# A change to a kernel

A Trainium2 kernel in raw Bass. Each change is traced through the code before it is run; then its result is given, and at the end why.

## The inputs

From the reference program:

~~~python
D_MODEL = 1024
BATCH = 1
SEQ = 256
DEPTH = 2
N_BRANCH = 4
MIX_W = D_MODEL // N_BRANCH
HEAD_DIM = 64
CONV_A_K = 31
NA_HEADS = MIX_W // HEAD_DIM
NA_ROWS = 8
NA_COLS = 16
GRID_W = 64
DIL_HEADS = MIX_W // HEAD_DIM
DIL_PAIRS = ((128, 1), (512, 4), (2048, 16))
SWA_Q_HEADS = MIX_W // HEAD_DIM
SWA_KV_HEADS = SWA_Q_HEADS // 2
SWA_WINDOW = 128
Q_BLOCK = 128
ROPE_THETA = 500000.0
ROPE_DIMS = HEAD_DIM // 4
D_FF = 2816
FFN_CONV_K = 3
EPS = 1e-6
NEG_INF = -1e30
IN_SIZES = (
    N_BRANCH * D_MODEL,
    2 * MIX_W,
    3 * NA_HEADS * HEAD_DIM,
    3 * DIL_HEADS * HEAD_DIM,
    SWA_Q_HEADS * HEAD_DIM,
    2 * SWA_KV_HEADS * HEAD_DIM,
)
N_IN = sum(IN_SIZES)
IN_SPLITS = [int(s) for s in np.cumsum(IN_SIZES)[:-1]]
CTX_LEN = 256
N_MOD = 9
D_MIX = 1024
F_GROUPS = 4
F_GROUP_DIM = 64
F_W = F_GROUPS * F_GROUP_DIM
CONV_HEADS = 4
CONV_HEAD_DIM = 64
CONV_W = CONV_HEADS * CONV_HEAD_DIM
CONV_K = 3
MLA_HEADS = 8
QK_NOPE = 64
QK_ROPE = 32
V_DIM = 64
OFF_F = 0
def setup_inputs(seed=0):
    out = dict(first_inputs(seed))
    for name, value in second_inputs(seed + 1).items():
        if name != "x":
            out[name + "_2"] = value
    return out
def setup_inputs(seed=0):
    import zlib
    import numpy as np
    out = dict(_drawn_inputs(seed))
    spreads = {}
    factors = {'g_mix': 3.826,
     'gate_b': 8.0,
     'a_conv_b': 5.487,
     'a_ln_g': 4.441,
     'a_ln_b': 8.0,
     'na_qn': 8.0,
     'na_kn': 8.0,
     'na_rpb': 3.624,
     'dil_qn': 8.0,
     'dil_kn': 8.0,
     'swa_qn': 8.0,
     'swa_kn': 8.0,
     'swa_sink': 8.0,
     'g_ffn': 2.687,
     'ffn_conv_b': 5.36,
     'ctx_2': 5.291,
     'ffn1_norm_2': 8.0,
     'mix_norm_2': 7.998,
     'q_norm_2': 64.0,
     'w_uq_2': 2.941,
     'kv_norm_2': 64.0,
     'ffn2_norm_2': 64.0,
     'final_norm_2': 8.162}
    for name, (base, spread) in spreads.items():
        noise = np.random.default_rng([zlib.crc32(name.encode()), seed]).standard_normal(out[name].shape)
        drawn = base * np.exp(spread * noise) if base else spread * noise
        out[name] = __import__('jax').numpy.asarray(drawn.astype(out[name].dtype))
    for name, factor in factors.items():
        out[name] = (out[name] * factor).astype(out[name].dtype)
    return out
~~~

## The kernel

This version passes the check below. Parts that the changes do not touch are left out, as marked.

~~~python
from contextlib import ExitStack
import numpy as np
import concourse.bass as bass
from concourse import mybir
ALU = mybir.AluOpType
ACT = mybir.ActivationFunctionType
F32 = mybir.dt.float32
F32R = mybir.dt.float32r
AX_X = mybir.AxisListType.X
P = 128
DEPTH = 2
D = 1024
DC = D // P
SEQ = 256
# ... lines 15 to 19 left out
GRID_W = 64
NA_ROWS, NA_COLS = 8, 16
RPB_R, RPB_C = 2 * NA_ROWS - 1, 2 * NA_COLS - 1
# ... lines 23 to 31 left out
MOD_UNITS = N_MOD * D // 256
# ... lines 33 to 37 left out
PAIR_MODS = ((1,) * 12, (1, 1, 1, 1, 1, 1, 0, 0))
TAPS = (3, 3, 1, 0, 3, 0, 0, 0)
SLOT_TAPS = ((1, 1, 1), (2, 1, 0, 0), (4, 1, 0, 2), (4, 1, 1, 2))
BRANCH_ORDER = (1, 2, 0, 3)
UNIT = 2048
# ... lines 43 to 48 stand in the diff
    t["ident"] = np.eye(P)
    t["ones"] = np.ones((P, P))
    t["heads"] = np.kron(np.eye(2), np.ones((DH, DH)))
    pos = np.arange(SEQ)
    inv = np.float32(500000.0) ** (-np.arange(0, 16, 2, dtype=np.float32) / np.float32(16))
    ang = (pos.astype(np.float32)[:, None] * inv[None, :].astype(np.float32)).astype(np.float32).astype(np.float64)
    cos, sin, rot = np.ones((DH, SEQ)), np.zeros((DH, SEQ)), np.zeros((DH, DH))
# ... lines 56 to 77 left out
        for half in range(2):
# ... lines 79 to 94 left out
SHARED = ("ident", "ones", "heads")
# ... lines 96 to 101 left out
        self.el = int(np.prod(shape))
# ... lines 103 to 106 left out
def plan_stream(A):
    ph = []
# ... lines 109 to 112 left out
    def cols(w, at0, step, width):
# ... lines 114 to 176 left out
        p.g, p.landed = [None] * p.n, [None] * p.n
# ... lines 178 to 182 left out
        p.after = q
# ... lines 184 to 240 left out
def build(nc, A, out, tables, where):
    phases, mod_phases, order = plan_stream(A)
    by_name = {p.name: p for p in phases}
    rows, column = [], {}
    def param(key, ap):
        column[key] = sum(r.shape[0] for r in rows)
# ... lines 247 to 266 left out
    param("final", vec(A["final_norm_2"]))
    n_rows = sum(r.shape[0] for r in rows)
    row_blocks = -(-n_rows // P)
    pieces = []
    r0 = 0
    for r in rows:
        done, n = 0, r.shape[0]
        while done < n:
            b, p0 = divmod(r0 + done, P)
            take = min(n - done, P - p0)
            if r.shape[1] == DH:
                pieces += [(b, p0, take, 0, DH, r), (b, p0, take, DH, P, r)]
            else:
# ... lines 280 to 285 stand in the diff
        def psum(name, shape):
            return ctx.enter_context(nc.psum_tensor(name, shape, F32))
        def sb_in(scope):
            return lambda name, shape, dt=F32: scope.enter_context(nc.sbuf_tensor(name, shape, dt))
# ... lines 290 to 293 left out
        def lead(behind):
            return [P, (behind - sum(held[1:])) % 512 // 4 or 128]
        raw = sb("raw", [P, RAW, UNIT])
        whi = sb("whi", [P, 2, UNIT], F32R)
        wlo = sb("wlo", [P, 2, UNIT], F32R)
        x = sb("x", [P, DC, SEQ])
        sq = sb("sq", [P, 2, 512])
        root = sb("root", [P, 512])
        rstd = sb("rstd", [P, 512])
# ... lines 303 to 305 left out
        par = sb("par", [P, row_blocks * P])
# ... lines 307 to 311 left out
        mods = sb("mods", [P, DEPTH, N_MOD * DC, 2])
        mod_gs = sb("mod_gs", [P, DEPTH, 3, DC, 2])
        mod_gates = sb("mod_gates", [P, DEPTH, 3, DC, 2])
        esink = sb("esink", [P, 2, 4])
        sink = sb("sink", [P, DEPTH, 4])
# ... lines 317 to 320 left out
        def tab(tile, names, name):
            first = where[names[0]][0]
            a, n = where[name]
            return tile[:, a - first:a - first + n]
# ... lines 325 to 331 stand in the diff
            h1_hi = q("h1_hi", [P, DC, SEQ], F32R)
            h1_lo = q("h1_lo", [P, DC, SEQ], F32R)
            with ExitStack() as s:
                q = sb_in(s)
# ... lines 336 to 339 left out
                v1 = q("v1", [P, 2, 640])
                pr1 = q("pr1", [P, 2, 512])
                prt1 = q("prt1", [P, 2, 512])
                y1 = q("y1", [P, 2, SEQ])
# ... lines 344 to 349 stand in the diff
                a1_lo = q("a1_lo", [P, FC, SEQ], F32R)
                cg = q("cg", [P, 2, SEQ])
                cu = q("cu", [P, 2, SEQ])
                sg1 = q("sg1", [P, 2, SEQ])
                af1 = q("af1", [P, 2, SEQ])
                cstage = q("cstage", [P, 2, D])
# ... lines 356 to 390 left out
        stat = psum("stat", [P, 512])
        op_ = psum("op", [P, 512])
        acc, sp_, (ptp, rotp) = ([b[:, i * 512:(i + 1) * 512] for i in range(2)] for b in (acc2, sp2, turns))
        ident = tab(shared, SHARED, "ident")
        ones = tab(shared, SHARED, "ones")
        heads = tab(shared, SHARED, "heads")
        def pcol(key, c=0):
            a = column[key]
            return par[:, a + c:a + c + 1]
        def pcol_at(key, off, j, i):
            if i is None:
                return pcol(key, off + j)
            return par[:, bass.ds(i * 4 + (column[key] + off + j), 1)]
        s_raw = [sem(f"s_raw{r}") for r in range(RAW)]
        s_hi = sem("s_hi")
        s_lo = sem("s_lo")
        s_half = sem("s_half")
        s_acc = sem("s_acc")
# ... lines 409 to 416 stand in the diff
        s_turned = sem("s_turned")
        s_sq = sem("s_sq")
        s_sum = sem("s_sum")
        s_flat = sem("s_flat")
# ... lines 421 to 481 left out
        def f32(ap):
            return ap.bitcast(F32)
        def resid(c, seg):
            return (x, xc)[seg][:, c, :]
        def norm_x(nseg, gain, hi, lo, bias=None, gain_of=None, split=False):
            def g(c, seg):
                return gain_of(c, seg) if gain_of else pcol(gain, c)
            return dict(chunks=[[(resid(c, s), s * SEQ, SEQ) for s in range(nseg)] for c in range(DC)],
                        width=nseg * SEQ, mat=ones, scale=1.0 / D,
                        jobs=[(resid(c, s), s * SEQ, SEQ, g(c, s), bias(c, s) if bias else None,
                               hi[:, c, s * SEQ:(s + 1) * SEQ], lo[:, c, s * SEQ:(s + 1) * SEQ])
                             for c, s in ([(c, s) for s in range(nseg) for c in range(DC)] if split else
                                          [(c, s) for c in range(DC) for s in range(nseg)])])
# ... lines 495 to 531 left out
        def pairs_block2(last):
# ... lines 533 to 544 left out
                            scores=[[score(2 * i + e, seg * SEQ + P * t, seg * SEQ, 512 // len(tiles)) for t in tiles]
                                    for e in range(2)],
                            v=[[v2[:, 2 * seg + kt, VD * (2 * i + e):VD * (2 * i + e) + VD] for kt in range(512 // w)]
                               for e in range(2)],
                            w=w, hi=h2_hi[:, 4 + i, q0:q0 + w], lo=h2_lo[:, 4 + i, q0:q0 + w]))
# ... lines 550 to 556 stand in the diff
        def rope2_done(l, k):
            return 4 * DEPTH + 2 * l + k + 1
        def c2_done(l):
            return sum(2 * (1 if m == DEPTH - 1 else 2) for m in range(l + 1))
        plain_total = 8 * DEPTH + DC
        def norm_mod(l, i, nseg):
            return norm_x(nseg, None, h2_hi, h2_lo,
                          bias=lambda c, s: mods[:, l, 3 * i * DC + c, s:s + 1],
                          gain_of=lambda c, s: mod_gs[:, l, i, c, s:s + 1], split=l == DEPTH - 1 and i == 1)
# ... lines 566 to 568 left out
        def bank_of(ph, j, m, ring=2):
# ... lines 570 to 589 left out
        def _(sp):
            def load(ph, j, g, unit):
                dst = raw[:, g % RAW, 0:ph.el]
                dst = dst.rearrange("p (c n) -> p c n", c=ph.shape[0])
                for where_to, src in ph.parts:
                    sp.dma_start(where_to(dst), src(unit)).then_inc(s_raw[g % RAW], 16)
            def slot_free(g):
                if g < RAW:
                    return
                p, j = order[g - RAW]
                if p.split:
# ... lines 601 to 606 stand in the diff
                if head == 0 and ph.n > 2 * RAW:
                    for p, j in (order[g - RAW] for g in ph.g[0:RAW]):
                        if not p.split:
# ... lines 610 to 615 stand in the diff
                            mod = mod_phases[l]
                            slot_free(mod.g[u])
                            load(mod, u, mod.g[u], u)
                    else:
                        sp.wait_ge(s_lo, sp.snap(i * 4 + (ph.s0 + j - RAW + 1)))
                        load(ph, j, ph.g[j], sp.snap(i * 4 + j))
            sp.wait_ge(s_turned, turned_total)
            sp.dma_start(out[0].rearrange("(t p) d -> p t d", p=P), ostage[:, :, :]).then_inc(s_out, 16)
            sp.wait_ge(s_out, 16)
        @block.gpsimd
# ... lines 626 to 636 stand in the diff
                if l:
                    pool.wait_ge(s_ya, l)
                    pool.wait_ge(s_peak, 6 * (l - 1) + 2)
                pool.memset(u1[:, :, 0:CONV_PAD], 0.0).then_inc(s_pad1, 1)
                pool.memset(u1[:, :, CONV_PAD + SEQ:], 0.0).then_inc(s_pad1, 1)
                base = A["na_rpb"][l]
                for half in range(2):
                    for t in range(2):
                        for h in range(4):
                            r = 2 * t + half
                            off = base.offset + h * RPB_R * RPB_C + (NA_ROWS - 1 - r) * RPB_C + NA_COLS - 1
                            src = bass.AP(tensor=base.tensor, offset=off - (GRID_W - 1), ap=[[1, GRID_W], [RPB_C, 4], [1, GRID_W]])
                            dst = rpb[half * GRID_W:(half + 1) * GRID_W, h, t * 256:(t + 1) * 256]
                            pool.dma_start(dst.rearrange("p (a c) -> p a c", c=GRID_W), src).then_inc(s_rpb, 16)
                ph = by_name[f"1.{l}.branch"]
                base = DC * BRANCH_ORDER[0]
                for j in range(1, BRANCHES - 1):
                    more = DC * BRANCH_ORDER[j]
                    for m in range(0, DC, 4):
# ... lines 656 to 658 left out
                        pool.tensor_tensor(gates[:, base + m:base + m + 4, :], gates[:, base + m:base + m + 4, :],
                                           gates[:, more + m:more + m + 4, :], ALU.add).then_inc(s_mix, 1)
                pool.wait_ge(s_mix, 12 * l + 4)
                more = DC * BRANCH_ORDER[-1]
                for m in range(DC):
                    pool.wait_ge(s_accfree, ph.t0 + DC * (BRANCHES - 1) + m + 1)
                    pool.tensor_tensor(gates[:, base + m, :], gates[:, base + m, :], gates[:, more + m, :],
                                       ALU.add).then_inc(s_mix, 1)
            pool.wait_ge(s_accfree, by_name[f"1.{DEPTH - 1}.up"].t0)
            pool.dma_start(cstage[:, :, :], A["ctx_2"][0].rearrange("(t p) d -> p t d", p=P)).then_inc(s_cx, 16)
# ... lines 669 to 675 left out
        def _(pe):
            n = Count()
            def turn(blocks):
                k = n("turn", 1)
                if k > 2:
                    pe.wait_ge(s_turned, k - 2)
                for b, src in enumerate(blocks):
                    r = src.shape[0]
                    ins = pe.transpose((ptp, op_)[k % 2][:, b * P:b * P + r], src, ident[0:r, 0:r])
                ins.then_inc(s_turn, 1)
            def norm(spec):
                if len(spec["chunks"]) == DC:
                    w_ = spec["width"]
                    pe.wait_ge(s_sum, n("sum", DC - 1))
                    if n("norm"):
                        pe.wait_ge(s_flat, n("norm"))
                    if n("mod"):
                        pe.wait_ge(s_modout, n("mod"))
                    pe.matmul(stat[:, 0:w_], spec["mat"], rstd[:, 0:w_], start=True, stop=False)
                    pe.wait_ge(s_sq, n("sq", sum(len(parts) for parts in spec["chunks"])))
                    pe.matmul(stat[:, 0:w_], spec["mat"], sq[:, n("sum") % 2, 0:w_], start=False, stop=True)\
                      .then_inc(s_sum, 1)
                    n("sum", 1)
                    n("norm", 1)
                    return
                for c, parts in enumerate(spec["chunks"]):
                    k = n("sq", len(parts))
                    pe.wait_ge(s_sq, k)
                    if c == 0 and n("norm"):
                        pe.wait_ge(s_flat, n("norm"))
                    if c == 0 and n("mod"):
                        pe.wait_ge(s_modout, n("mod"))
                    pe.matmul(stat[:, 0:spec["width"]], spec["mat"], sq[:, n("sum") % 2, 0:spec["width"]],
                              start=(c == 0), stop=(c == len(spec["chunks"]) - 1)).then_inc(s_sum, 1)
                    n("sum", 1)
                n("norm", 1)
            def unit(name, j, i, hi, lo, width, weights, c0=0, ring=2):
                ph = by_name[name]
                s = ph.s0 + j
                pe.wait_ge(s_lo, at(ph.s0 + 1, j, i))
# ... lines 716 to 734 left out
            def first_units(name, hi, lo, width, fresh):
# ... lines 736 to 738 left out
                for step in range(DC + lag):
                    if step < DC:
                        pe.wait_ge(s_hl, n("hl", fresh))
                    for e, k in ((0, step), (1, step - lag)):
                        if not 0 <= k < DC:
                            continue
                        if k == 0:
                            pe.wait_ge(s_lo, ph.s0 + e + 1)
                        for m in range(2):
                            bank = bank_of(ph, e, m, 4)[:, 0:width]
                            cols = slice(k * 256 + m * P, k * 256 + m * P + P)
# ... lines 750 to 755 left out
            def down(name, hi, lo, width, c0, alo0):
                ph = by_name[name]
                for j in range(DC):
                    s, t = ph.s0 + j, ph.t0 + j
                    pe.wait_ge(s_lo, s + 1)
# ... lines 761 to 770 left out
            def values(t, hi, lo, c0, nk, tok, wcols, slot, width):
# ... lines 772 to 774 left out
                cols = slice(tok * P, tok * P + P)
# ... lines 776 to 791 left out
            def head_turn(a):
                b = n("job") + a
                pe.wait_ge(s_prob, b + 1)
                pe.wait_ge(s_pts, b) if b else pe.wait_ge(s_turned, n("turn"))
# ... lines 796 to 818 left out
            def rotate(l, p):
                pe.wait_ge(s_plain, 8 * l + p + 1)
                bank, w = rotp if p == 2 else op_, 512 if p < 5 else 256
                if p == 3:
                    pe.wait_ge(s_turned, n("turn"))
# ... lines 824 to 860 left out
            def mod_unit(l, u):
                k = n("mod", 1) - 1
                g = mod_phases[l].g[u]
                pe.wait_ge(s_raw[g % RAW], mod_phases[l].landed[u])
# ... lines 865 to 868 left out
                for c in range(DC):
                    w = raw[:, g % RAW, c * 256:(c + 1) * 256].rearrange("p (m q i) -> p m q i", m=2, q=4)
# ... lines 871 to 874 left out
            def gap_mods(name):
                pe.wait_ge(s_flat, n("norm"))
                for lu in SITES["gap", name]:
                    mod_unit(*lu)
# ... lines 879 to 896 stand in the diff
                    if name == "nav":
                        norm(norm_heads(l, 0))
                    if name == "dilq":
                        norm(norm_heads(l, 1))
                        flip(l, 0)
                        flip(l, 1)
                    if name == "dilv":
                        norm(norm_heads(l, 2))
                        flip(l, 2)
                        flip(l, 3)
                    if name == "swq":
                        norm(norm_heads(l, 3))
                        rotate(l, 2)
                    if name in ("nav", "dilv"):
                        pe.wait_ge(s_lo, ph.s0 + 1)
# ... lines 912 to 919 left out
                pe.wait_ge(s_lo, ph.s0 + 1)
                pe.wait_ge(s_accfree, ph.t0 - 1)
                for k in range(DC):
                    bank, cols = acc[ph.t0 % 2][:, 0:SEQ], slice(k * 256, k * 256 + P)
# ... lines 924 to 943 left out
                pe.wait_ge(s_flat, n("norm"))
                for lu in SITES["slot", l, 0]:
                    mod_unit(*lu)
                for k in range(1, len(pairs)):
# ... lines 948 to 962 left out
                    if late:
                        pe.wait_ge(s_flat, n("norm"))
# ... lines 965 to 990 left out
                pe.wait_ge(s_lo, ph.s0 + 1)
                pe.wait_ge(s_accfree, ph.t0 - 2)
                for k in range(DC):
                    pe.wait_ge(s_mixlo, DC * l + k + 1)
                    for m in range(2):
                        cols = slice(k * 256 + m * P, k * 256 + m * P + P)
# ... lines 997 to 1018 left out
            for l in range(DEPTH):
# ... lines 1020 to 1049 left out
                for seg in range(1 if last else 2):
                    f = n("four")
                    if seg == 0:
                        pe.wait_ge(s_exp, n("job"))
                        pe.wait_ge(s_pts, n("job"))
                        pe.wait_ge(s_turned, n("turn"))
# ... lines 1056 to 1084 left out
                pe.wait_ge(s_lo, ph.s0 + 1)
# ... lines 1086 to 1111 left out
                pe.wait_ge(s_flat, n("norm"))
# ... lines 1113 to 1129 left out
            norm(norm_final())
            pe.wait_ge(s_plain, plain_total)
            pe.wait_ge(s_pts, n("job"))
            pe.wait_ge(s_olo, n("job"))
            for t in range(2):
                for c in range(0, DC, 4):
                    turn([fin[:, c + e, t * P:(t + 1) * P] for e in range(4)])
# ... lines 1137 to 1146 stand in the diff
                ph = by_name[name]
                to, e = next_unit(ph, j)
                if to is None:
                    return
                s, el, slot = ph.s0 + j + 1, to.el, to.g[e] % RAW
                act.wait_ge(s_raw[slot], at(to.landed[e], 0, i, 4 * ph.loads))
                if s >= 2:
                    act.wait_ge(s_acc, at(ph.t0, j, i, ph.tiles))
                copy(whi[:, s % 2, 0:el], raw[:, slot, 0:el]).then_inc(s_hi, 1)
            def turned(dst):
                k = n("turn", 1)
                act.wait_ge(s_turn, k)
                src = (ptp, op_)[k % 2]
                w = int(np.prod(dst.shape[1:]))
                src = src[:, 0:w]
                if len(dst.shape) == 3:
                    src = src.rearrange("p (a b) -> p a b", a=dst.shape[1])
                copy(dst, src).then_inc(s_turned, 1)
# ... lines 1165 to 1169 left out
            def round_second(ph, part):
                s, slot, half = ph.s0 + 1, ph.g[1] % RAW, ph.el // 2
                cols = slice(part * half, part * half + half)
                if part == 0:
                    act.wait_ge(s_raw[slot], ph.landed[1])
                    if s >= 2:
                        act.wait_ge(s_acc, ph.t0)
                copy(whi[:, s % 2, cols], raw[:, slot, cols]).then_inc((s_half, s_hi)[part], 1)
            def square(spec, c):
                k = n("sum", 1)
                if k > 2:
                    act.wait_ge(s_sum, k - 2)
                for src, lo_, w in spec["chunks"][c]:
                    act.activation(sq[:, (k - 1) % 2, lo_:lo_ + w], src, ACT.Square).then_inc(s_sq, 1)
# ... lines 1184 to 1188 left out
            def load_sqrt():
                act.activation(warm[:, :], eps[:, :], ACT.Sqrt)
            def last_square(spec, ph):
                round_second(ph, 0)
                act.wait_ge(s_accfree, ph.t0)
                square(spec, DC - 1)
                round_second(ph, 1)
                take_root(spec)
            def take_root(spec):
                k = n("norm", 1)
                w_ = spec["width"]
                if k == 1:
                    act.wait_ge(s_eps, 1)
                else:
                    act.wait_ge(s_rstd, k - 1)
                act.wait_ge(s_flat, k)
                act.activation(few[:, 0:w_ // 32], root[:, 0:w_].rearrange("p (b r) -> p b r", r=32)[:, :, 0],
                               ACT.Sqrt, bias=eps[:, 0:1], scale=spec["scale"]).then_inc(s_root, 1)
# ... lines 1207 to 1225 left out
            def round_norm(spec):
                for src, lo_, w, g_, b_, hi, lo in spec["jobs"]:
# ... lines 1228 to 1232 left out
                    if b_ is None:
                        copy(hi, v).then_inc(s_hh, 1)
                    else:
                        act.activation(hi, v, ACT.Identity, bias=b_).then_inc(s_hh, 1)
            def tile_out(t, dst, w, **kw):
                act.wait_ge(s_acc, t + 1)
                src = acc[t % 2][:, 0:w]
# ... lines 1240 to 1257 left out
            def head_turned(a):
# ... lines 1259 to 1262 left out
                copy(prt1[:, :, :], turns[:, :].rearrange("p (e k) -> p e k", e=2)).then_inc(s_pts, 1)
            def head_hi(a, job):
                b = n("job") + a
                act.wait_ge(s_o, b + 1)
                copy(job["hi"], op_[:, 0:SEQ]).then_inc(s_ohi, 1)
# ... lines 1268 to 1281 left out
            def pair_turned(a, job):
                b = n("job") + a
                act.wait_ge(s_pt, b + 1)
                if b >= 2:
                    act.wait_ge(s_o, b - 1)
                copy(prt2[:, b % 2, :, :], turns[:, :].rearrange("p (e k) -> p e k", e=2)).then_inc(s_pts, 1)
            def pair_hi(a, job):
# ... lines 1289 to 1305 stand in the diff
                ph = by_name[nm + "glu"]
                round_next(nm + "glu", 1, None)
                act.wait_ge(s_pad1, 2 * (l + 1))
                for m in range(2):
                    tile_out(ph.t0 + m, u1[:, m, CONV_PAD:CONV_PAD + SEQ], SEQ, scale=0.5).then_inc(s_accfree, 1)
                for m in range(2):
# ... lines 1312 to 1317 stand in the diff
                        a = column[key]
                        act.activation(cond[:, :, s:s + 1], par[:, a:a + DC].rearrange("p (c a) -> p c a", a=1),
                                       ACT.Silu).then_inc(s_cond, 1)
                pairs = pairs_block1(l)
                for q_, name in enumerate(("naq", "nak", "nav", "dilq", "dilk", "dilv", "swq", "swkv")):
                    round_next(nm + name, 0, None)
                    ph = by_name[nm + name]
                    for p, behind in ((0, "nav"), (1, "dilq"), (2, "dilv"), (3, "swq")):
                        if name == behind:
                            take_root(norm_heads(l, p))
# ... lines 1328 to 1343 left out
                def gate_out(gate):
                    ph = by_name[nm + "gates"]
                    for m in range(2):
                        t = ph.t0 + 2 * gate + m
                        act.wait_ge(s_acc, t + 1)
                        act.activation(gates[:, 2 * gate + m, :], acc[t % 2][:, 0:SEQ], ACT.Tanh, scale=0.5,
                                       bias=pcol(("gate_b", l), 2 * gate + m)).then_inc(s_accfree, 1)
# ... lines 1351 to 1383 left out
                copy(br_hi[:, 0:2, :], y1[:, :, :], scale=0.5).then_inc(s_yhi, 1)
# ... lines 1385 to 1387 left out
                for c in range(DC):
                    act.wait_ge(s_mix, 12 * l + 5 + c)
                    copy(h1_hi[:, c, :], gates[:, DC * BRANCH_ORDER[0] + c, :], scale=0.5).then_inc(s_mixhi, 1)
# ... lines 1391 to 1396 left out
                for j, i in steps(act, FC, 2):
# ... lines 1398 to 1401 left out
                    if j >= 2:
                        act.wait_ge(s_af, at(FC * l - 1, j, i))
                        dst = a1_hi[:, j - 2, :] if i is None else a1_hi[:, bass.ds(i * 4 + (j - 2), 1), :].rearrange("p a t -> p (a t)")
                        copy(dst, af1[:, j % 2, :]).then_inc(s_ahi, 1)
# ... lines 1406 to 1408 left out
                    for half, dst in enumerate((cg, cu)):
                        act.activation(dst[:, j % 2, :], bank_of(ph, j, half, 4)[:, 0:SEQ], ACT.Identity, scale=wcol(1, half, j, i),
                                       bias=pcol_at(("ffn_conv_b", l), half * FC, j, i)).then_inc(s_cen, 1)
# ... lines 1412 to 1414 left out
                for j in (FC, FC + 1):
                    act.wait_ge(s_af, FC * l + j - 1)
                    copy(a1_hi[:, j - 2, :], af1[:, j % 2, :]).then_inc(s_ahi, 1)
# ... lines 1418 to 1424 left out
                if l == DEPTH - 1:
                    act.wait_ge(s_turned, n("turn"))
# ... lines 1427 to 1432 left out
            for l in range(DEPTH):
# ... lines 1434 to 1465 left out
                for j in range(4):
# ... lines 1467 to 1469 left out
                    for m in range(2):
                        act.wait_ge(s_acc, ph.t0 + 2 * j + m + 1)
                        bank = bank_of(ph, j, m, 4)[:, 0:T]
                        if j == 2:
                            copy(u2[:, m, 0:nseg, 1:1 + SEQ], bank.rearrange("p (s t) -> p s t", s=nseg)).then_inc(s_accfree, 1)
                        else:
                            copy((fr, cb)[j][:, m, 0:T], bank).then_inc(s_accfree, 1)
# ... lines 1477 to 1492 left out
                for seg in range(nseg):
                    f = n("four", 1)
                    for ch in range(2):
# ... lines 1496 to 1498 left out
                        copy(fab[:, ch, :, :], sp_[ch][:, :].rearrange("p (a b) -> p a b", a=2)).then_inc(s_f1e, 1)
# ... lines 1500 to 1516 left out
                for k in range(len(pairs) + 2):
# ... lines 1518 to 1523 left out
                    if 0 <= k - 1 < len(convs):
# ... lines 1525 to 1527 left out
                        copy(h2_hi[:, 2 + ch, seg * SEQ:(seg + 1) * SEQ], conv_out(j)).then_inc(s_c2hi, 1)
# ... lines 1529 to 1545 left out
        def _(dve):
            n = Count()
            def settle():
                dve.drain()
            def rest_next(name, j, i):
# ... lines 1551 to 1554 left out
                s, el, slot = ph.s0 + j + 1, to.el, to.g[e] % RAW
                dve.wait_ge(s_hi, at(ph.s0 + 2, j, i))
                dve.tensor_tensor(wlo[:, s % 2, 0:el], raw[:, slot, 0:el], f32(whi[:, s % 2, 0:el]),
                                  ALU.subtract).then_inc(s_lo, 1)
# ... lines 1559 to 1563 left out
            def rest_second(ph, part):
                s, slot, half = ph.s0 + 1, ph.g[1] % RAW, ph.el // 2
                cols = slice(part * half, part * half + half)
                if part == 0:
                    dve.wait_ge(s_half, n("half", 1))
                else:
                    dve.wait_ge(s_hi, s + 1)
                ins = dve.tensor_tensor(wlo[:, s % 2, cols], raw[:, slot, cols], f32(whi[:, s % 2, cols]), ALU.subtract)
                if part == 1:
                    ins.then_inc(s_lo, 1)
            def add_square(spec, c):
                w_ = spec["width"]
                squared = n("sq", len(spec["chunks"][c]))
                if c < DC - 1:
                    dve.wait_ge(s_sq, squared)
                    v = sq[:, n("chunk") % 2, 0:w_]
                    settle()
                    if c == 0:
                        dve.tensor_copy(rstd[:, 0:w_], v).then_inc(s_sum, 1)
                    else:
                        dve.tensor_tensor(rstd[:, 0:w_], rstd[:, 0:w_], v, ALU.add).then_inc(s_sum, 1)
                n("chunk", 1)
            def flatten(spec):
# ... lines 1587 to 1590 left out
                dve.wait_ge(s_sum, n("chunk"))
                dve.transpose(root[:, 0:w_], stat[:, 0:w_]).then_inc(s_flat, 1)
            def scale_norm(spec, flat=False, second=None):
                k = n("norm", 1)
                w_ = spec["width"]
                if not flat:
                    flatten(spec)
                dve.wait_ge(s_root, k)
                dve.reciprocal(inv[:, 0:w_ // 32], few[:, 0:w_ // 32])
                settle()
                dve.transpose(rstd[:, 0:w_], inv[:, 0:w_ // 32].rearrange("p (b r) -> p b r", r=1)
                              .broadcast_to([P, w_ // 32, 32])).then_inc(s_rstd, 1)
                settle()
                late = None
                def rest(job, k):
                    src, lo_, w, g_, b_, hi, lo = job
                    v = hf[:, (k - 1) % 2, 0:w]
                    dve.wait_ge(s_hh, k)
                    if b_ is None:
                        dve.tensor_tensor(lo, v, f32(hi), ALU.subtract).then_inc(s_hl, 1)
                    else:
                        dve.scalar_tensor_tensor(lo, v, b_, f32(hi), ALU.add, ALU.subtract).then_inc(s_hl, 1)
                for e, job in enumerate(spec["jobs"]):
                    src, lo_, w, g_, b_, hi, lo = job
                    r = rstd[:, lo_:lo_ + w]
                    if second and e == 4:
                        rest_second(second, 1)
                    if lo is None:
                        dve.scalar_tensor_tensor(hi, src, g_, r, ALU.mult, ALU.mult).then_inc(s_plain, 1)
                        continue
                    k = n("hf", 1)
                    if k > 2:
                        dve.wait_ge(s_hl, k - 2)
                    dve.scalar_tensor_tensor(hf[:, (k - 1) % 2, 0:w], src, g_, r, ALU.mult, ALU.mult).then_inc(s_hf, 1)
                    if late:
                        rest(*late)
                    late = (job, k)
                if late:
                    rest(*late)
            def head_peaks(a, job):
# ... lines 1631 to 1642 left out
                else:
                    dve.tensor_scalar(npeak2[:, b % 2, :], peak2[:, b % 2, :], -1.0, None, ALU.mult).then_inc(s_peak, 1)
# ... lines 1645 to 1664 left out
            def head_lo(a, job):
                b = n("job") + a
                dve.wait_ge(s_ohi, b + 1)
                dve.tensor_tensor(job["lo"], op_[:, 0:SEQ], f32(job["hi"]), ALU.subtract).then_inc(s_olo, 1)
            def rope_heads(p):
# ... lines 1670 to 1680 left out
                dve.tensor_tensor(pair, pair, rt, ALU.add).then_inc(s_roped, 1)
            def tilt(l, h):
                mask = tab(t1, BLOCK1, "na_bias").rearrange("p (a c) -> p a c", a=1).broadcast_to([P, 8, GRID_W])
                dve.wait_ge(s_flip, 4 * l + h + 1)
                dve.tensor_tensor(rpb[:, h, :].rearrange("p (b c) -> p b c", c=GRID_W),
                                  sp_[h % 2][:, :].rearrange("p (b c) -> p b c", c=GRID_W), mask, ALU.add).then_inc(s_rpbm, 1)
# ... lines 1687 to 1705 left out
            def pair_lo(a, job):
                b = n("job") + a
                dve.wait_ge(s_ohi, b + 1)
                dve.tensor_tensor(job["lo"], op_[:, 0:job["w"]], f32(job["hi"]), ALU.subtract).then_inc(s_olo, 1)
            def mod_out(key):
# ... lines 1711 to 1718 left out
                for l in range(DEPTH):
# ... lines 1720 to 1724 left out
                    ins = dve.tensor_tensor(mods[:, l, 2 * u:2 * u + 2 * w, :],
                                            mod_t[:, b, 64 * e:64 * e + 64 * w]
                                            .rearrange("p (m s) -> p m s", m=2 * w)[:, :, 0:2],
                                            par[:, first:first + 2 * w].rearrange("p (m a) -> p m a", a=1)
                                            .broadcast_to([P, 2 * w, 2]), ALU.add)
# ... lines 1730 to 1733 left out
            def mod_finish(l, s_i):
                settle()
                v = mods[:, l, :, :]
                a = column[(("ffn1_norm_2", "mix_norm_2", "ffn2_norm_2")[s_i], l)]
                g_ = par[:, a:a + DC].rearrange("p (c a) -> p c a", a=1).broadcast_to([P, DC, 2])
                dve.scalar_tensor_tensor(mod_gs[:, l, s_i, :, :], v[:, (3 * s_i + 1) * DC:(3 * s_i + 2) * DC, :], 1.0, g_,
                                         ALU.add, ALU.mult)
# ... lines 1741 to 1762 stand in the diff
                    dve.scalar_tensor_tensor(u, y1[:, m, :], 1.0, u, ALU.add, ALU.mult)
                settle()
                dve.wait_ge(s_tab1, 16)
                if l == 0:
                    dve.wait_ge(s_sink, 32)
                def taps(first, many):
                    for j in range(first, first + many):
                        if j:
                            settle()
# ... lines 1772 to 1780 left out
                for q_, name in enumerate(("naq", "nak", "nav", "dilq", "dilk", "dilv", "swq")):
                    part = {"nav": 0, "dilq": 1, "dilv": 2, "swq": 3}.get(name)
# ... lines 1783 to 1818 left out
                for k in range(1, len(pairs)):
# ... lines 1820 to 1847 left out
                    if k == 5:
                        dve.wait_ge(s_zt, l + 1)
                        dve.scalar_tensor_tensor(y1[:, :, :], sg_conv, 1.0, y1[:, :, :], ALU.add, ALU.mult).then_inc(s_ya, 1)
# ... lines 1851 to 1857 left out
                dve.scalar_tensor_tensor(br_lo[:, 0:2, :], y1[:, :, :], 0.5, f32(br_hi[:, 0:2, :]),
                                         ALU.mult, ALU.subtract).then_inc(s_ylo, 1)
                mod_out(("slot", l, len(pairs) - 1))
                n("job", len(pairs))
                def mixed(c):
                    dve.wait_ge(s_mixhi, DC * l + c + 1)
                    dve.scalar_tensor_tensor(h1_lo[:, c, :], gates[:, DC * BRANCH_ORDER[0] + c, :], 0.5, f32(h1_hi[:, c, :]),
                                             ALU.mult, ALU.subtract).then_inc(s_mixlo, 1)
                ph = by_name[nm + "branch"]
                for j in range(BRANCHES):
                    for m in range(DC):
# ... lines 1869 to 1873 left out
                        dve.scalar_tensor_tensor(gate, gate, 1.0, bank_of(ph, j, m, 4)[:, 0:SEQ], ALU.add, ALU.mult).then_inc(s_accfree, 1)
# ... lines 1875 to 1880 left out
                for j in range(4):
# ... lines 1882 to 1885 left out
                    for m in range(2):
                        t = ph.t0 + 2 * j + m
                        dve.wait_ge(s_acc, t + 1)
                        dve.tensor_tensor(x[:, 2 * j + m, :], acc[t % 2][:, 0:SEQ], x[:, 2 * j + m, :], ALU.add).then_inc(s_accfree, 1)
# ... lines 1890 to 1895 left out
                def value(j):
                    b = j % 2
                    dve.tensor_tensor(af1[:, b, :], sg1[:, b, :], cu[:, b, :], ALU.mult).then_inc(s_af, 1)
                def rest_a(j, i):
                    hi, lo = ((w[:, j, :] if i is None else w[:, bass.ds(i * 4 + j, 1), :].rearrange("p a t -> p (a t)"))
                              for w in (a1_hi, a1_lo))
                    dve.tensor_tensor(lo, af1[:, j % 2, :], f32(hi), ALU.subtract).then_inc(s_alo, 1)
                for j, i in steps(dve, FC, 2):
# ... lines 1904 to 1918 left out
                    for half, dst in enumerate((cg, cu)):
                        dve.scalar_tensor_tensor(dst[:, b, 0:SEQ - 1], bank_of(ph, j, half, 4)[:, 1:SEQ], wcol(2, half, j, i),
                                                 dst[:, b, 0:SEQ - 1], ALU.mult, ALU.add).then_inc(s_accfree, 1)
# ... lines 1922 to 1927 left out
                for h in range(2):
                    ph = by_name[nm + f"down{h}"]
                    spec = norm_mod(0, 0, 2) if l == DEPTH - 1 else norm_x(1, ("g_mix", l + 1), h1_hi, h1_lo)
                    for j, i in steps(dve, DC):
# ... lines 1932 to 1936 left out
                        dve.tensor_tensor(x[:, j, :], down_bank(ph, j)[:, 0:SEQ], x[:, j, :], ALU.add).then_inc(s_accfree, 1)
# ... lines 1938 to 1940 left out
            for l in range(DEPTH):
# ... lines 1942 to 1950 left out
                def ffn(name, nseg, spec, s_i, after, after_ph):
# ... lines 1952 to 1954 left out
                    for h in range(2):
                        base = alo0 + n("up", FH) - FH
                        ph = by_name[f"{name}.up{h}"]
                        def part(w, j, i):
                            return w[:, j, 0:T] if i is None else w[:, bass.ds(i * 4 + j, 1), 0:T].rearrange("p a t -> p (a t)")
                        for j, i in steps(dve, FH, 2):
# ... lines 1961 to 1968 left out
                            dve.tensor_tensor(hi, sg2[:, b, 0:T], bank_of(ph, j, 1, 4)[:, 0:T], ALU.mult).then_inc(s_accfree, 1)
# ... lines 1970 to 2107 left out
~~~

## The check

Each version is built for the chip and then run in the instruction-level simulator with its race detector on. The run must end, and the outputs must be finite and agree with the reference within bounds. A version can fail by a data race, a semaphore race, a deadlock, NaN or inf, wrong values, a read of memory that it has not written, or a refusal by the build. The simulator fills memory that was never written with NaN and refuses most reads of bytes that still belong to an earlier tile. The race detector takes semaphore waits and drains, with what follows from them, as order. Queue order serves between TensorE's matmuls and transposes, except in the row-tile case below; on another engine it does not order a compute instruction's write after an earlier compute instruction's read, whatever the distance. It also counts as data races, when nothing orders them, two engines on one PSUM bank and 32-partition quadrant, reads included; two matmuls from different row tiles of one tiling mode into one bank and quadrant; and two Pool instructions in which different Q7 cores both read or both write the same 16 partitions, the cores being counted from each operand's start partition. A wait on an engine's compute instruction covers its earlier compute instructions. Most reads of SBUF or PSUM bytes last written under another tensor's name are refused, padding included.

## Change 1, to the kernel above

~~~diff
--- before.py
+++ after.py
@@ -43,6 +43,7 @@
 RAW = 4
 NEG = -1e30
 LAG = {512: 3, 256: 6}
+POOL_PIECES = 12
 MLA_SCALE = float(NOPE + ROPE) ** -0.5
 def table_arrays():
     t = {}
@@ -280,6 +281,10 @@
                 pieces.append((b, p0, take, 0, P, r[done:done + take, :]))
             done += take
         r0 += n
+    first_pieces = [p for p in pieces if p[0] == 0]
+    later_pieces = [p for p in pieces if p[0] > 0]
+    pool_pieces, sp_pieces = later_pieces[:POOL_PIECES], later_pieces[POOL_PIECES:]
+    blocks_turned = [range(1)] + [range(b, min(b + 4, row_blocks)) for b in range(1, row_blocks, 4)]
     with ExitStack() as ctx:
         def sem(name):
             return ctx.enter_context(nc.semaphore(name))
@@ -325,7 +330,6 @@
         with ExitStack() as s:
             q = sb_in(s)
             stage = q("stage", [P, 2, D])
-            prow = q("prow", [P, row_blocks, P])
         with ExitStack() as s1:
             q = sb_in(s1)
             q("lead1", lead(288))
@@ -344,6 +348,7 @@
                 u1 = q("u1", [P, 2, SEQ + 2 * CONV_PAD])
                 rpb = q("rpb", [P, 4, 512])
                 t1 = q("t1", [P, sum(where[k][1] for k in BLOCK1)])
+                prow = q("prow", [P, row_blocks, P])
             with ExitStack() as s:
                 q = sb_in(s)
                 a1_hi = q("a1_hi", [P, FC, SEQ], F32R)
@@ -409,8 +414,12 @@
         s_accfree = sem("s_accfree")
         s_shared = sem("s_shared")
         s_x = sem("s_x")
-        s_prow = sem("s_prow")
-        s_prow_odd = sem("s_prow_odd")
+        s_x_late = sem("s_x_late")
+        s_prow_first = sem("s_prow_first")
+        s_prow_pool = sem("s_prow_pool")
+        s_prow_sp = sem("s_prow_sp")
+        s_head_hi = sem("s_head_hi")
+        s_head_lo = sem("s_head_lo")
         s_tab1 = sem("s_tab1")
         s_eps = sem("s_eps")
         s_turn = sem("s_turn")
@@ -550,7 +559,7 @@
             return out_
         def score_banks(b):
             return (sp2, acc2)[b % 2]
-        row_turns = -(-row_blocks // 4)
+        row_turns = len(blocks_turned)
         turned_total = 4 + row_turns + 4 + 4
         def rope_done(l, p):
             return 4 * l + p - 1
@@ -601,6 +610,7 @@
                     sp.wait_ge(s_lo, p.s0 + j + 1)
                 else:
                     sp.wait_ge(s_modmm, mod_at(p, j) + 1)
+            sp.wait_ge(s_x, 16)
             for ph in phases:
                 given = [j for j in range(ph.n) if ph.mods[j]]
                 head = min(ph.n, given[-1] + 1 + RAW) if given else 0
@@ -610,6 +620,9 @@
                             sp.wait_ge(s_modmm, mod_at(p, j) + 1)
                 for j, i in steps(sp, ph.n, head):
                     if i is None:
+                        if ph.g[j] == RAW:
+                            for b, p0, take, c0, c1, src in sp_pieces:
+                                sp.dma_start(prow[p0:p0 + take, b, c0:c1], src).then_inc(s_prow_sp, 16)
                         slot_free(ph.g[j])
                         load(ph, j, ph.g[j], j)
                         for l, u in ph.mods[j]:
@@ -626,11 +639,21 @@
         def _(pool):
             pool.memset(eps[:], EPS).then_inc(s_eps, 1)
             pool.memset(cond[:, :, :], 0.0).then_inc(s_condzero, 1)
-            for b, p0, take, c0, c1, src in pieces[1::2]:
-                pool.dma_start(prow[p0:p0 + take, b, c0:c1], src).then_inc(s_prow_odd, 16)
+            for b, p0, take, c0, c1, src in pool_pieces:
+                pool.dma_start(prow[p0:p0 + take, b, c0:c1], src).then_inc(s_prow_pool, 16)
+            def first_low(j, part):
+                half = phases[0].el // 2
+                cols = slice(part * half, part * half + half)
+                return pool.tensor_tensor(wlo[:, j, cols], raw[:, j, cols], f32(whi[:, j, cols]), ALU.subtract)
+            pool.wait_ge(s_head_hi, 1)
+            first_low(0, 0).then_inc(s_head_lo, 1)
+            pool.wait_ge(s_head_hi, 2)
+            first_low(1, 0)
+            pool.wait_ge(s_lo, 1)
+            pool.wait_ge(s_hi, 2)
+            first_low(1, 1).then_inc(s_lo, 1)
             for l in range(DEPTH):
                 pool.dma_start(sink[:, l, :], A["swa_sink"][l:l + 1, :].broadcast_to([P, 4])).then_inc(s_sink, 16)
-            pool.wait_ge(s_turned, 4 + row_turns)
             a, n = where[BLOCK1[0]][0], t1.shape[1]
             pool.dma_start(t1[:, :], tables[:, a:a + n]).then_inc(s_tab1, 16)
             for l in range(DEPTH):
@@ -879,18 +902,32 @@
             pe.wait_ge(s_shared, 16)
             pe.wait_ge(s_x, 16)
             for c in range(0, DC, 2):
+                if c == DC // 2:
+                    pe.wait_ge(s_x_late, 16)
                 turn([stage[:, t, (c + e) * P:(c + e + 1) * P] for e in range(2) for t in range(2)])
-            norm(norm_x(1, ("g_mix", 0), h1_hi, h1_lo))
-            pe.wait_ge(s_prow, 16 * len(pieces[0::2]))
-            pe.wait_ge(s_prow_odd, 16 * len(pieces[1::2]))
-            for b in range(0, row_blocks, 4):
-                turn([prow[0:min(P, n_rows - e * P), e, :] for e in range(b, min(b + 4, row_blocks))])
+            def turn_rows(blocks):
+                turn([prow[0:min(P, n_rows - b * P), b, :] for b in blocks])
+            pe.wait_ge(s_sq, 8)
+            for e in range(2):
+                pe.matmul(stat[:, 0:SEQ], ones, sq[:, 1, e * SEQ:(e + 1) * SEQ], start=(e == 0), stop=False)
+            pe.wait_ge(s_sum, 7)
+            pe.matmul(stat[:, 0:SEQ], ones, rstd[:, 0:SEQ], start=False, stop=True).then_inc(s_sum, 1)
+            n("sum", 8)
+            n("sq", 8)
+            n("norm", 1)
+            pe.wait_ge(s_prow_first, 16 * len(first_pieces))
+            turn_rows(blocks_turned[0])
             for l in range(DEPTH):
                 nm = f"1.{l}."
                 if l:
                     norm(norm_x(1, ("g_mix", l), h1_hi, h1_lo))
                     gap_mods(nm + "glu")
                 first_units(nm + "glu", h1_hi, h1_lo, SEQ, 1)
+                if l == 0:
+                    pe.wait_ge(s_prow_pool, 16 * len(pool_pieces))
+                    pe.wait_ge(s_prow_sp, 16 * len(sp_pieces))
+                    for blocks in blocks_turned[1:]:
+                        turn_rows(blocks)
                 pairs = pairs_block1(l)
                 for name in ("naq", "nak", "nav", "dilq", "dilk", "dilv", "swq"):
                     ph = by_name[nm + name]
@@ -1137,10 +1174,12 @@
         @block.scalar
         def _(act):
             n = Count()
-            act.dma_start(stage[:, :, :], A["x"][0].rearrange("(t p) d -> p t d", p=P)).then_inc(s_x, 16)
+            x_rows = A["x"][0].rearrange("(t p) d -> p t d", p=P)
+            act.dma_start(stage[:, :, 0:D // 2], x_rows[:, :, 0:D // 2]).then_inc(s_x, 16)
             act.dma_start(shared[:, :], tables[:, 0:3 * P]).then_inc(s_shared, 16)
-            for b, p0, take, c0, c1, src in pieces[0::2]:
-                act.dma_start(prow[p0:p0 + take, b, c0:c1], src).then_inc(s_prow, 16)
+            act.dma_start(stage[:, :, D // 2:], x_rows[:, :, D // 2:]).then_inc(s_x_late, 16)
+            for b, p0, take, c0, c1, src in first_pieces:
+                act.dma_start(prow[p0:p0 + take, b, c0:c1], src).then_inc(s_prow_first, 16)
             def copy(out_, in_, **kw):
                 return act.activation(out_, in_, ACT.Copy, **kw)
             def round_next(name, j, i):
@@ -1289,17 +1328,31 @@
                 b = n("job") + a
                 act.wait_ge(s_o, b + 1)
                 copy(job["hi"], op_[:, 0:job["w"]]).then_inc(s_ohi, 1)
+            def first_high(j, part):
+                half = phases[0].el // 2
+                cols = slice(part * half, part * half + half)
+                if part == 0:
+                    act.wait_ge(s_raw[j], phases[0].landed[j])
+                copy(whi[:, j, cols], raw[:, j, cols]).then_inc((s_head_hi, s_hi)[part], 1)
+            def turned_rows(blocks):
+                turned(par[:, blocks[0] * P:min((blocks[-1] + 1) * P, n_rows)])
+            act.wait_ge(s_eps, 1)
+            load_sqrt()
             for c in range(0, DC, 2):
-                turned(x[:, c:c + 2, :])
-            act.wait_ge(s_raw[0], 16)
-            copy(whi[:, 0, 0:phases[0].el], raw[:, 0, 0:phases[0].el]).then_inc(s_hi, 1)
-            spec = norm_x(1, ("g_mix", 0), h1_hi, h1_lo)
-            act.wait_ge(s_turned, 4)
-            for c in range(DC - 1):
-                square(spec, c)
-            last_square(spec, phases[0])
-            for b in range(0, row_blocks, 4):
-                turned(par[:, b * P:min((b + 4) * P, n_rows)])
+                k = n("turn", 1)
+                act.wait_ge(s_turned, k)
+                if c >= 4:
+                    act.wait_ge(s_sum, c - 2)
+                act.activation(sq[:, (k - 1) % 2, :].rearrange("p (a b) -> p a b", a=2), x[:, c:c + 2, :],
+                               ACT.Square).then_inc(s_sq, 2)
+                if c == 2:
+                    first_high(0, 0)
+            n("sum", 8)
+            turned_rows(blocks_turned[0])
+            first_high(0, 1)
+            first_high(1, 0)
+            take_root(norm_x(1, ("g_mix", 0), h1_hi, h1_lo))
+            first_high(1, 1)
             for l in range(DEPTH):
                 nm = f"1.{l}."
                 round_norm(norm_x(1, ("g_mix", l), h1_hi, h1_lo))
@@ -1312,6 +1365,8 @@
                     act.wait_ge(s_acc, ph.t0 + 3 + m)
                     act.activation(y1[:, m, :], bank_of(ph, 1, m, 4)[:, 0:SEQ], ACT.Tanh, scale=0.5).then_inc(s_accfree, 1)
                 if l == 0:
+                    for blocks in blocks_turned[1:]:
+                        turned_rows(blocks)
                     act.wait_ge(s_condzero, 1)
                     act.wait_ge(s_turned, 4 + row_turns)
                     for s, key in enumerate(("c", "c_ctx")):
@@ -1741,22 +1796,44 @@
                 dve.tensor_scalar(mod_gates[:, l, s_i, :, :], v[:, (3 * s_i + 2) * DC:(3 * s_i + 3) * DC, :],
                                   1.0 if s_i == 1 else 0.5, None, ALU.mult).then_inc(s_mod, 1)
                 settle()
+            for c in range(0, DC, 2):
+                k = c // 2 + 1
+                dve.wait_ge(s_turn, k)
+                dve.tensor_copy(x[:, c:c + 2, :], (ptp, op_[:, :])[k % 2].rearrange("p (a b) -> p a b", a=2)).then_inc(s_turned, 1)
+                if c == DC - 2:
+                    continue
+                dve.wait_ge(s_sq, c + 2)
+                v = sq[:, (k - 1) % 2, :]
+                if c == 0:
+                    dve.tensor_copy(rstd[:, :], v).then_inc(s_sum, 2)
+                else:
+                    settle()
+                    dve.tensor_tensor(rstd[:, :], rstd[:, :], v, ALU.add).then_inc(s_sum, 2)
+            settle()
+            dve.tensor_tensor(rstd[:, 0:SEQ], rstd[:, 0:SEQ], rstd[:, SEQ:], ALU.add).then_inc(s_sum, 1)
+            n("chunk", 8)
+            n("sq", 8)
+            half = phases[0].el // 2
             dve.wait_ge(s_hi, 1)
-            dve.tensor_tensor(wlo[:, 0, 0:phases[0].el], raw[:, 0, 0:phases[0].el], f32(whi[:, 0, 0:phases[0].el]),
+            dve.wait_ge(s_head_lo, 1)
+            dve.tensor_tensor(wlo[:, 0, half:2 * half], raw[:, 0, half:2 * half], f32(whi[:, 0, half:2 * half]),
                               ALU.subtract).then_inc(s_lo, 1)
-            for c in range(DC):
-                add_square(norm_x(1, ("g_mix", 0), h1_hi, h1_lo), c)
-            rest_second(phases[0], 0)
             flatten(norm_x(1, ("g_mix", 0), h1_hi, h1_lo))
-            dve.wait_ge(s_turned, 4 + row_turns)
-            for l in range(DEPTH):
-                a = column[("gate_b", l)]
-                dve.tensor_scalar(par[:, a:a + 32], par[:, a:a + 32], 0.5, None, ALU.mult)
+            dve.wait_ge(s_turned, 5)
             for l in range(DEPTH):
                 nm = f"1.{l}."
-                scale_norm(norm_x(1, ("g_mix", l), h1_hi, h1_lo), flat=(l == 0), second=by_name[nm + "glu"])
+                if l == 0:
+                    scale_norm(norm_x(1, ("g_mix", l), h1_hi, h1_lo), flat=True)
+                    dve.wait_ge(s_lo, 2)
+                else:
+                    scale_norm(norm_x(1, ("g_mix", l), h1_hi, h1_lo), second=by_name[nm + "glu"])
                 mod_out(("gap", nm + "glu"))
                 rest_next(nm + "glu", 1, None)
+                if l == 0:
+                    dve.wait_ge(s_turned, 4 + row_turns)
+                    for b in range(DEPTH):
+                        a = column[("gate_b", b)]
+                        dve.tensor_scalar(par[:, a:a + 32], par[:, a:a + 32], 0.5, None, ALU.mult)
                 dve.wait_ge(s_accfree, by_name[nm + "naq"].t0)
                 for m in range(2):
                     u = u1[:, m, CONV_PAD:CONV_PAD + SEQ]
~~~

### Trace

1. Hunks in order.
 - `POOL_PIECES = 12`. `pieces` is split into `first_pieces` (block 0), `pool_pieces` and `sp_pieces`; `blocks_turned` lists the row turns.
 - `prow` moves out of the scope of `stage` and sits after `t1`.
 - Semaphores: `s_prow` and `s_prow_odd` go; six new ones come. `row_turns` is redefined.
 - SP waits for `s_x`, and issues `sp_pieces` where `ph.g[j] == RAW`.
 - Pool issues its pieces, computes three quarters of the first two `wlo` units, and drops its wait on `s_turned`.
 - PE has a hand-written first norm; row turns after block 0 follow the first glu.
 - ACT loads x in halves, squares in pairs, and rounds `whi` by halves.
 - DVE copies x out of PSUM, sums pairs, and halves `gate_b` later.

2. Do the x turns keep their banks? Turn k uses `(ptp, op_)[k % 2]`: k=1 `op_`, 2 `ptp`, 3 `op_`, 4 `ptp`, 5 `op_`. PE waits `s_turned >= k - 2` from k=3 on. DVE waits `s_turn >= k`, copies 512 columns into `x[:, c:c+2, :]` and increments. Blocks run e then t, which matches the (a b) view. Turn 5 is evacuated by ACT, whose counter stands at 4, after it has waited `s_turned >= 4`. The two incrementing engines are therefore ordered.

3. Is `stage` read too early? Turns c=0 and c=2 read columns 0 to 511, covered by `s_x` 16. The wait at `c == DC // 2` covers columns 512 to 1023. `h1_hi`, in the reused area, is written only after the norm, which needs all x turns.

4. The square sums, by value.
 - ACT c=0 writes `sq[:,0]` (`s_sq` 2) and c=2 writes `sq[:,1]` (4). c=4 waits `s_sum` 2 and writes slot 0 (6). c=6 waits `s_sum` 4 and writes slot 1 (8).
 - DVE waits 2, copies slot 0 to `rstd` (`s_sum` 2); waits 4, adds slot 1 (4); waits 6, adds slot 0 (6). After a drain it folds the halves (7).
 - PE waits `s_sq` 8 and multiplies both halves of slot 1 (chunks 6 and 7), waits `s_sum` 7, then adds `rstd` (chunks 0 to 5) with `start=False`, giving 8.
 All eight chunks enter once, with one `start` on `stat`. DVE's dependent adds have `settle()` before them.

5. Do later norms agree with these counts? PE sets sum 8, sq 8, norm 1; DVE sets chunk 8, sq 8; ACT sets sum 8. The next square is k=9, waits 7 and writes slot 0, last read at `s_sum` 6. k=10 waits 8 and writes slot 1, last read by PE. `flatten` waits `s_sum` 8 before `rstd` is rewritten. Removing `last_square` and `rest_second` for `phases[0]` drops both the increment of `s_half` and DVE's count, so the next such pair meets value 1.

6. Is `then_inc(..., 2)` on ACT and DVE legal? The overview page of the Trainium skill lists compute semaphores as incremented by 1. The printed text shows no refusal of a 2 by the builder. Values 2, 4, 6 satisfy the thresholds used. A small build risk remains.

7. First weight units.
 - ACT: (0,0) gives `s_head_hi` 1; (0,1) gives `s_hi` 1; (1,0) gives `s_head_hi` 2; (1,1) gives `s_hi` 2.
 - Pool computes `wlo[:,0]` first half after head 1 and raises `s_head_lo`. DVE waits for `s_hi` 1 and `s_head_lo` 1, computes the second half and raises `s_lo` to 1, so that value covers both halves.
 - Pool waits head 2 and computes (1,0); waits `s_lo` 1 and `s_hi` 2, computes (1,1) and raises `s_lo` to 2. DVE waits for 2 before `rest_next` raises 3. No semaphore race follows.
 Operands are SBUF only, so Pool may take them. All three use full partitions from 0, so each Q7 core keeps its own 16.

8. Are `raw` and `whi` reused safely? Slot 0 is freed by `s_lo` 1, which includes Pool's and ACT's reads. Slot 1 is freed by `s_lo` 2 from Pool after `s_hi` 2. ACT rewrites `whi` unit slots after `s_acc`, and PE reached that through the same `s_lo` values. Closed.

9. Cycle check. ACT (0,0) needs raw, which SP loads after `s_x`, an already issued DMA. ACT then needs turn 5; PE needs `s_sq` 8, `s_sum` 7 and the block 0 DMAs, none of which wait for weights beyond ACT's (0,0). DVE needs (0,1), then flattens; `take_root` follows, then (1,1), then Pool's `s_lo` 2. `scale_norm` waits on ACT's `round_norm`, which starts after (1,1). No cycle is found.

10. Who issues `sp_pieces`? The test needs a phase unit with g=4 in the branch `i is None`. glu has units 0 and 1; naq and nak can have 2 and 3, nav 4. If a mod unit held g=4, the pieces would never be sent and PE would stop on `s_prow_sp`. `plan_stream` is left out. At l=0 `gap_mods` is skipped for glu, and cond is made only after glu, which fits no mod that early. The DMAs precede `slot_free(4)`, so they do not depend on the turns.

11. Does block 0 cover what is read after `s_turned` 5? The first `scale_norm` reads `pcol(("g_mix", 0))`. The parameter order is left out; an offset of 121 or more would read columns not yet turned. Nothing printed shows that. The other `par` uses, cond, taps and the halving of `gate_b`, follow the wait 4 + row_turns on DVE or on ACT. ACT reads `gate_b` in `gate_out` later, after units whose `wlo` DVE issued behind that update.

12. Late row turns: turn 6 uses `ptp`, 7 `op_`, each waiting k - 2. `first_units` uses the four-bank ring of acc and sp, so it does not touch them. ACT reaches the turns after the glu tiles, which PE has finished. DVE waits for them after `rest_next`, so neither blocks the other. `head_turn` at b=0 and `rotate` p=3 wait `s_turned` against the same counter, so changed parity is covered.

13. Pool's removed wait. `t1`, `u1` and `rpb` lie beyond `h1_hi` and `h1_lo`, 16 KiB, while `stage` is 8 KiB from the scope's start. `prow`, which now sits after `t1`, shares no bytes with them. The later `a1_*` tensors in that area are written by engines that passed the row turns, and `cstage` waits `s_accfree`. `prow` grows by row_blocks times 512 bytes, a multiple of 512; the total cannot be formed.

14. Ranking: the unseen g=4 owner, the g_mix column, the space and the increment by 2 are possible only. The riskiest new access is Pool's write of `wlo` shared with DVE, closed by `dve.wait_ge(s_head_lo, 1)` and `pool.wait_ge(s_lo, 1)`. The forecast is that the version passes.

Verdict before the run: it passes the check (chance of passing: 77 in 100).

### Result

The version passed the check.

## Why change 1 passed

A near version failed with a data race:

~~~text
PsumBankConflict: PSUM bank conflict (core 0): Activation READ(op) and the earlier DVE READ(op) both use PSUM bank 7, partitions 0-31, and nothing orders them: the earlier instruction is DVE instruction #1 and engine Activation is only synchronized with DVE instructions through #0.
Prior Instruction I-21076 : DVE TensorCopy wait:S[s_turn]>=1 out=[dt.float32@x_set:[[2048, 128], [1, 512]]] in=[dt.float32@op_set:[[512, 128], [1, 512]]]  update:S[s_turned]++1
Current Instruction I-17811 : ACT Activation out=[dt.float32@sq_set:[[1024, 128], [1, 512]]] in=[dt.float32@op_set:[[512, 128], [1, 512]], 0, 1, 0] func=ActivationFunctionType.Square  update:S[s_sq]+=2
~~~

From that version to this one:

~~~diff
--- before.py
+++ after.py
@@ -905,6 +905,4 @@
                 if c == DC // 2:
                     pe.wait_ge(s_x_late, 16)
-                if c >= 4:
-                    pe.wait_ge(s_sq, c - 2)
                 turn([stage[:, t, (c + e) * P:(c + e + 1) * P] for e in range(2) for t in range(2)])
             def turn_rows(blocks):
@@ -1343,8 +1341,9 @@
             for c in range(0, DC, 2):
                 k = n("turn", 1)
-                act.wait_ge(s_turn, k)
+                act.wait_ge(s_turned, k)
                 if c >= 4:
                     act.wait_ge(s_sum, c - 2)
-                act.activation(sq[:, (k - 1) % 2, :], (ptp, op_[:, :])[k % 2], ACT.Square).then_inc(s_sq, 2)
+                act.activation(sq[:, (k - 1) % 2, :].rearrange("p (a b) -> p a b", a=2), x[:, c:c + 2, :],
+                               ACT.Square).then_inc(s_sq, 2)
                 if c == 2:
                     first_high(0, 0)
~~~

The easiest place to break was the squaring of x. After turn k, DVE copies the bank `(ptp, op_[:, :])[k % 2]` into `x[:, c:c+2, :]` on `dve.wait_ge(s_turn, k)`. ACT must not touch that bank meanwhile. This version's ACT does `act.wait_ge(s_turned, k)`, which DVE's copy raises, and squares `x[:, c:c + 2, :]` from SBUF. The wait orders the read after the write of x, and reading x instead of the bank leaves DVE the bank's only reader.

The near version had `act.wait_ge(s_turn, k)` and squared the PSUM bank itself, so PE's one increment released both readers. The message names this pair for k=1: DVE TensorCopy I-21076 and ACT Square I-17811, both reading `op`, bank 7, with nothing ordering them.

The deciding rule is in the stated check and the message: two engines on one PSUM bank and quadrant conflict when nothing orders them, reads included. The Trainium skill's PSUM page agrees, and reports ScalarE-read with VectorE-read raising the error on trn2.

Since ACT no longer reads the turn banks in this loop, PE's removed `pe.wait_ge(s_sq, c - 2)` is not needed: `pe.wait_ge(s_turned, k - 2)` in `turn` covers DVE's evacuation.

The trace in hindsight. Step 2 came nearest: it gives DVE as the evacuator of turns 1 to 4. Step 4 recounts correctly (`s_sq` 2, 4, 6, 8; `s_sum` 2, 4, 6, 7, 8), but never quotes `act.wait_ge(s_turned, k)` or asks which memory ACT squares, so the decisive line was not tested. Step 14 put the main risk on `wlo` instead.

Steps 10, 11 and 13 rested on left-out unit order, column order and placement; step 12 on the left-out body of `bank_of`. The pass settles, for build and simulator, the sending of `sp_pieces`, the `g_mix` columns, the space and step 6's increment by 2. On a chip these are not run.

To carry over. When a change gives a PSUM bank's evacuation to one engine and a second engine needs the same values, check whether the second reads the bank or the SBUF copy, and whether it waits on the evacuator's semaphore rather than the producer's.
